# A change to a kernel

A Trainium2 kernel in raw Bass. Each change is traced through the code before it is run; then its result is given, and at the end why.

## The inputs

From the reference program:

~~~python
D_MODEL = 1024
BATCH = 1
SEQ = 256
DEPTH = 4
N_MIXERS = 3
HEAD_DIM = 64
ROT_DIM = HEAD_DIM // 4
ROPE_THETA = 500000.0
NORM_EPS = 1e-6
D_FF = 4 * D_MODEL
DIFF_HEADS = D_MODEL // (2 * HEAD_DIM)
DIFF_QK_WIDTH = DIFF_HEADS * 2 * HEAD_DIM
DIFF_V_DIM = 2 * HEAD_DIM
DIFF_IN = 2 * DIFF_QK_WIDTH + DIFF_HEADS * DIFF_V_DIM
DENSE_Q_BLOCK = 128
MOBA_HEADS = D_MODEL // HEAD_DIM
MOBA_BLOCK = 256
MOBA_TOPK = 3
MOBA_Q_CHUNK = 32
MOBA_IN = 3 * MOBA_HEADS * HEAD_DIM
SWA_HEADS = D_MODEL // HEAD_DIM
SWA_KV_HEADS = SWA_HEADS // 8
SWA_WINDOW = 128
SWA_Q_BLOCK = SWA_WINDOW
SWA_IN = (SWA_HEADS + 2 * SWA_KV_HEADS) * HEAD_DIM
N_DIFF = (DEPTH + 2) // 3
N_MOBA = (DEPTH + 1) // 3
N_SWA = DEPTH // 3
DEPTH_2 = 2
D_MIX = D_MODEL
CONV_WIDTH = D_MIX // 4
CONV_GROUPS = 4
CONV_K = 31
MLA_HEADS = 8
MLA_NOPE = 64
MLA_ROPE = 32
MLA_QK = MLA_NOPE + MLA_ROPE
MLA_V = 64
MLA_WIDTH = MLA_HEADS * MLA_V
Q_LORA = 768
KV_LORA = 256
ROPE_THETA_2 = 10000.0
Q_BLOCK = 128
def setup_inputs(seed=0):
    out = dict(first_inputs(seed))
    for name, value in second_inputs(seed + 1).items():
        if name != "x":
            out[name + "_2"] = value
    return out
def setup_inputs(seed=0):
    import zlib
    import numpy as np
    out = dict(_drawn_inputs(seed))
    spreads = {}
    factors = {'conv_b_2': 4.944,
     'conv_ln_g_2': 4.622,
     'conv_ln_b_2': 8.0,
     'conv_pw_b_2': 6.974,
     'q_norm_g_2': 8.0,
     'kv_norm_g_2': 3.597,
     'qk_q_g_2': 8.0,
     'qk_k_g_2': 8.0,
     'sg_ln_g_2': 8.0,
     'sg_ln_b_2': 8.0,
     'branch_norm_g_2': 2.853}
    for name, (base, spread) in spreads.items():
        noise = np.random.default_rng([zlib.crc32(name.encode()), seed]).standard_normal(out[name].shape)
        drawn = base * np.exp(spread * noise) if base else spread * noise
        out[name] = __import__('jax').numpy.asarray(drawn.astype(out[name].dtype))
    for name, factor in factors.items():
        out[name] = (out[name] * factor).astype(out[name].dtype)
    return out
~~~

## The kernel

This version passes the check below. Parts that the changes do not touch are left out, as marked.

~~~python
import math
from contextlib import ExitStack
import concourse.bass as bass
import numpy as np
from concourse import mybir
FP32 = mybir.dt.float32
FP32R = mybir.dt.float32r
INT32 = mybir.dt.int32
BF16 = mybir.dt.bfloat16
ALU = mybir.AluOpType
ACT = mybir.ActivationFunctionType
AXIS = mybir.AxisListType
P = 128
SEQ, D = 256, 1024
TT = SEQ // P
KT = D // P
FF = 4 * D
DEPTH, DEPTH_2 = 4, 2
HEAD = 64
# ... lines 20 to 32 left out
CW, SGW, MLAW = 256, 256, 512
# ... lines 34 to 37 left out
A0, GLU0, ZC0, CQ0, CKV0, KR0, ZM0, U0, V0, ZS0 = 0, 256, 512, 768, 1536, 1792, 1824, 2336, 2592, 2848
BLOCKS_2 = [("w_in_2", GLU0 - CW, KT, 512), ("w_in_2", CQ0 + 256, KT, 512), ("w_in_2", ZC0, KT, 512),
            ("w_in_2", CKV0, KT, KVL + ROPE2), ("w_in_2", U0, KT, 512), ("w_uq_2", 0, QL // P, 384), ("w_ukv_2", 0, KVL // P, 512),
            ("w_uq_2", 384, QL // P, 384), ("w_ukv_2", 512, KVL // P, 512), ("w_in_2", ZM0, KT, MLAW),
            ("w_in_2", ZS0, KT, SGW), ("conv_pw_w_2", 0, CW // P, CW)]
# ... lines 43 to 52 left out
ROWS_A = [("conv_w_2", DEPTH_2 * CONV_K * 2), ("conv_b_2", DEPTH_2 * 2)]
ROWS_B = [("attn_norm_g", DEPTH * KT), ("mlp_norm_g", DEPTH * KT), ("diff_subln_g", 2), ("norm_g_2", DEPTH_2 * KT),
          ("q_norm_g_2", DEPTH_2 * 6), ("kv_norm_g_2", DEPTH_2 * 2), ("branch_norm_g_2", DEPTH_2 * KT),
          ("sg_b_2", DEPTH_2 * 4), ("final_norm_g", KT), ("conv_ln_g_2", DEPTH_2 * 2),
          ("conv_ln_b_2", DEPTH_2 * 2)]
N_ROWS_A = sum(n for _, n in ROWS_A)
N_ROWS_B = sum(n for _, n in ROWS_B)
ROW_AT = {}
for _rows in (ROWS_A, ROWS_B):
    _at = 0
    for _name, _n in _rows:
        ROW_AT[_name] = _at
        _at += _n
SPREAD_2 = [("conv_pw_b_2", CW), ("sg_ln_g_2", SGW), ("sg_ln_b_2", SGW),
# ... lines 67 to 76 left out
    def one(self, k=1):
        self.n += k
        return self.sem, k
    def after(self, k=1):
        self.n += k
        return self.sem, self.n
    def now(self, back=0):
        return self.sem, self.n - back
# ... lines 85 to 108 left out
        self.vacant, self.filled, self.emptied = {}, {}, {}
# ... lines 110 to 125 left out
        self.emptied = [self.of[f"emptied{p}"] for p in range(10)]
# ... lines 127 to 130 left out
def build(nc, a, out):
    ctx = ExitStack()
    with ctx:
        def sb(name, shape, dt=FP32):
            return ctx.enter_context(nc.sbuf_tensor(name, shape, dt))
# ... lines 136 to 167 left out
        qkv = sb("qkv", [P, TT, IN_COLS])
# ... lines 169 to 174 left out
        colsB = sb("colsB", [P, N_ROWS_B])
# ... lines 176 to 178 left out
        wsg = sb("wsg", [P, DEPTH_2, 4, P])
        pos_i = sb("pos_i", [P, TT], INT32)
        pos = sb("pos", [P, TT])
        inv = sb("inv", [P, HALF])
        cos1 = sb("cos1", [P, TT, HALF])
        sin1 = sb("sin1", [P, TT, HALF])
        cs2 = sb("cs2", [P, 2, TT, HALF2])
        ang = sb("ang", [P, TT, HALF])
        turns_of = sb("turns_of", [P, TT, HALF])
        rope_tmp = sb("rope_tmp", [P, 4 * TT * 8 * HALF])
        lams = sb("lams", [P, 4])
        neglam = sb("neglam", [P, 2])
        ss = sb("ss", [P, 12])
        var = sb("var", [P, 12])
        lnv = sb("lnv", [P, 12])
        guess = sb("guess", [P, 12])
        fix = sb("fix", [P, 12])
        rstd = sb("rstd", [P, 12])
        ss16 = sb("ss16", [P, 32])
        lnv16 = sb("lnv16", [P, 32])
        guess16 = sb("guess16", [P, 32])
        fix16 = sb("fix16", [P, 32])
        var16 = sb("var16", [P, 32])
        rstd16 = sb("rstd16", [P, 32])
        mx = sb("mx", [P, 2, 2, 2])
        negm = sb("negm", [P, 2, 2, 2])
        snk = sb("snk", [P, 8, 2, 2])
        eps = sb("eps", [P, 2])
        gains_c = sb("gains_c", [P, DEPTH_2, 2])
        negr = sb("negr", [P, 16])
        floors = sb("floors", [P, HEAD_PAIRS, TT])
        sums = sb("sums", [P, 8, 2, 2])
# ... lines 211 to 216 stand in the diff
        def risen(part):
            return qkv[:, 1, part * 512:(part + 1) * 512].rearrange("p (j n) -> p j n", j=2)
        def risen_to(x, b, part):
            return x[:, b, part:part + 3:2, :]
        lamv = kfull[:, 0, 0:4 * P].rearrange("p (a n) -> p a n", a=4)
        conv_hi, conv_lo = (qkv_r[:, :, c:c + CW] for c in (GLU0, A0))
        pair = [ctx.enter_context(nc.psum_tensor(f"pair{i}", [P, 2, BANK], FP32)) for i in range(4)]
        sem_names = ["raw_loaded0", "raw_loaded1", "raw_loaded2", "hi_split", "lo_split", "block_used",
                     "filled0", "filled1", "filled2", "filled3", "filled4", "filled5", "filled6", "filled7", "filled8",
                     "filled9",
                     "emptied0", "emptied1", "emptied2", "emptied3", "emptied4", "emptied5", "emptied6", "emptied7", "emptied8",
                     "emptied9",
                     "x_loaded0", "x_loaded1", "first_loaded0", "first_loaded1", "first_loaded2", "first_loaded3", "second_loaded0", "second_loaded1", "params_loaded", "lambdas_loaded", "tables_loaded", "gains_first", "rows_loaded", "mixing_loaded", "gains_loaded", "spread_loaded",
                     "pool_step", "consts_made", "mixing_masked", "dve_step", "angles_ready", "sines_ready", "lams_summed", "lams_ready", "params_ready",
# ... lines 231 to 237 stand in the diff
        def slot(buf, s, T, w, at=0):
            return buf[:, s, at:at + T * w].rearrange("p (t n) -> p t n", t=T)
        def halves(n):
            return [slice(0, n // 2), slice(n // 2, n)]
        def first_part(i):
            n = KT * BANK // FIRST_PARTS
            return slice(i * n, (i + 1) * n)
        def block_plan():
            full, plan = KT * BANK, []
            for mixer in MIXERS:
                plan += [(halves(KT * w), 1 if mixer == "swa" else 2) for _, w in in_blocks(mixer)] + [(halves(full), 1)] * (2 + 2 * (FF // BANK))
            for _ in range(DEPTH_2):
                for group in IN_SLOT_2:
                    sizes = [BLOCKS_2[b][2] * BLOCKS_2[b][3] for b in group]
                    parts = halves(sizes[0]) if len(group) == 1 else [slice(0, sizes[0]), slice(sizes[0], sum(sizes))]
                    plan.append((parts, len(group)))
                plan += [(halves(full), 2), (halves(full), 1)]
            return plan
        def uses_before(blocks):
            uses = []
            for mixer in MIXERS:
                uses += [2] * (len(in_blocks(mixer)) + 2 + 2 * (FF // BANK))
            for _ in range(DEPTH_2):
                uses += [2 * len(group) for group in IN_SLOT_2] + [2, 2]
            return sum(uses[:blocks])
        def gain(name, layer, n=KT):
            at = ROW_AT[name] + layer * n
            return lambda kt: colsB[:, at + kt:at + kt + 1]
        def gain_latent(layer):
            q, kv = gain("q_norm_g_2", layer, 6), gain("kv_norm_g_2", layer, 2)
            return lambda kt: q(kt) if kt < 6 else kv(kt - 6)
# ... lines 269 to 273 left out
        def param2(name):
            at, n = SPREAD_AT[name]
            return spread[:, at:at + n]
        def lanes(ap, shape):
            return ap.to_broadcast(shape)
# ... lines 279 to 287 left out
        FIRST_PARTS = 4
# ... lines 289 to 470 left out
        def heads(mixer, hp, c):
            if mixer == "mla":
                return [(part[0:QK2, hp % 2, c, :], part[0:QK2, hp % 2, 2 + c, :]) for part in (qk_hi, qk_lo)]
            rows = slice(c * HEAD, (c + 1) * HEAD)
            if mixer != "swa":
                return [(part[rows, hp // 2 % 2, hp % 2, :], part[rows, hp // 2 % 2, 2 + hp % 2, :]) for part in (qk_hi, qk_lo)]
            k = hp // 4
            return [(part[rows, 0, hp % 4, :], part[rows, 1, k, :]) for part in (qk_hi, qk_lo)]
# ... lines 479 to 501 left out
        def y_tile(kt):
# ... lines 503 to 507 left out
            return lambda tt: qkv[:, tt, U0 + (kt - 6) * P:U0 + (kt - 5) * P]
        def branch(n):
            return [qkv[:, :, ZC0:ZC0 + CW], qbuf[:, :, 0:MLAW], qkv[:, :, U0:U0 + SGW]][n]
# ... lines 511 to 550 left out
        def _(act):
# ... lines 552 to 649 left out
            def exponentials(mixer, hp, done):
# ... lines 651 to 657 left out
                m.then_inc(*done)
# ... lines 659 to 822 left out
            def second(layer):
# ... lines 824 to 832 left out
                for step in scalar_steps():
# ... lines 834 to 836 left out
                    elif what == "glu":
                        act.wait_ge(*written[0])
                        act.activation(qkv[:, :, GLU0:GLU0 + CW], qkv[:, :, GLU0:GLU0 + CW], ACT.Sigmoid)\
# ... lines 840 to 851 left out
                    elif what == "shared":
                        act.wait_ge(*t["rstd_ready"].after())
                        kr = qkv[:, :, KR0:KR0 + ROPE2].unsqueeze(2)
                        act.activation(kfull[:, :, :].rearrange("p t (h d) -> p t h d", d=QK2)[:, :, :, NOPE:QK2],
                                       lanes(kr, [P, TT, H2, ROPE2]), ACT.Copy).then_inc(*t["shared_key_copied"].one())
# ... lines 857 to 860 left out
                    elif what == "conv_silu":
                        act.wait_ge(*t.filled[5].after())
                        g, b = gain("conv_ln_g_2", layer, 2), gain("conv_ln_b_2", layer, 2)
                        for ct in range(2):
                            m = act.activation(qkv[:, ct, 0:CW], pair_tile(5, ct), ACT.Silu, scale=g(ct), bias=b(ct))
                        m.then_inc(*t.emptied[5].one())
                        conv_read = t.emptied[5].now()
                        act.activation(qkv[:, :, ZC0:ZC0 + CW], qkv[:, :, ZC0:ZC0 + CW], ACT.Silu).then_inc(*t["zsilu_ready"].one())
# ... lines 869 to 883 left out
                    elif what == "gelu":
                        act.wait_ge(*written[4])
                        for c in (V0, U0):
                            act.activation(qkv[:, :, c:c + SGW], qkv[:, :, c:c + SGW], ACT.Gelu_apprx_tanh)\
                                .then_inc(*t["gelu_ready"].one())
                        act.preload_act_table_set(LOG_AND_EXP)
                    elif what == "conv_operand":
                        act.wait_ge(*conv_read)
                        act.activation(conv_hi, qkv[:, :, 0:CW], ACT.Copy).then_inc(*t["conv_hi_ready"].one())
                    elif what == "gates":
                        act.wait_ge(*written[10])
                        for c, w in ((ZS0, SGW), (ZM0, MLAW)):
# ... lines 896 to 905 left out
                    elif what == "branches":
                        act.wait_ge(*t["branches_ready"].after())
                        if n == 0:
                            sum_squares([branch(x)[:, tt, :] for x in (0, 2) for tt in range(TT)], 8,
                                        [ypad[:, ct, CONV_K - 1:] for ct in range(2)])
                            roots([(TT, CW), (TT, SGW)], 8)
# ... lines 912 to 928 left out
                if layer == DEPTH_2 - 1:
                    passed()
            def load_rows(tile_at, rows, base, sem):
                for name, n in rows:
                    v = a[name]
                    at = ROW_AT[name] - base
# ... lines 935 to 937 left out
            def late_columns(uses):
                act.wait_ge(*uses.filled["late"])
                act.activation(wsg[:, :, :, :].rearrange("p l g t -> p l (g t)"), pair[3][:, :, :], ACT.Copy)\
# ... lines 941 to 943 left out
                act.activation(colsB[:, N_FIRST:], pair[2][:, 1, 0:N_ROWS_B - N_FIRST], ACT.Copy).then_inc(*uses.empty("late_rows"))
# ... lines 945 to 954 left out
            act.activation(colsB[:, 0:N_FIRST], pair[2][:, 0, 0:N_FIRST], ACT.Copy).then_inc(*t.emptied[2].one())
# ... lines 956 to 969 left out
            for layer in range(DEPTH_2):
                second(layer)
        @block.tensor
        def _(pe):
# ... lines 974 to 1046 left out
            def accumulate(x_hi, x_lo, first, last, order, eighth=None, closing=False, operand=None, tiles=range(4), ending=False):
# ... lines 1048 to 1051 left out
                for u in some:
# ... lines 1053 to 1069 left out
                    elif ending and (n, f) == (1, 3):
                        m.then_inc(*t["last_tile"].one())
# ... lines 1072 to 1125 left out
            def score_products(mixer, hp):
                p = score_pair(mixer, hp)
                for rows, cols, keys in ((slice(P, 2 * P), slice(P, 3 * P), SEQ), (slice(0, P), slice(0, P), P)):
                    for i, j in ((0, 0), (0, 1), (1, 0)):
                        for c in range(2):
                            parts = heads(mixer, hp, c)
                            pe.matmul(pair[p][:, c, cols], parts[i][0][:, rows], parts[j][1][:, 0:keys],
# ... lines 1133 to 1368 left out
            def second(layer):
                for step in tensor_steps():
                    what, n = step[0], step[1]
                    if what == "in":
                        block_products(layer, n, step[2])
                    elif what == "conv_in":
                        free(0)
                        if layer == 0:
                            keep_busy(pair[0][:, 0, :], BUSY_CONV)
                        pe.wait_ge(*t["glu_ready"].after())
                        for ct in range(2):
                            for tt in range(TT):
                                m = pe.transpose(pair[0][:, 0, ct * SEQ + tt * P:ct * SEQ + (tt + 1) * P], conv_tile(ct)(tt),
                                                 ident[:, :])
                        m.then_inc(*t.filled[0].one())
                    elif what == "latents":
                        pe.wait_ge(*t.emptied[2].now(1))
                        pe.wait_ge(*t.emptied[3].now())
                        turn(range(0, 4), 0, latent_tile)
                        turn(range(4, 8), 1, latent_tile)
                    elif what == "conv_norm":
                        pe.wait_ge(*t["tap_added"].after(2 * CONV_K))
                        free(4)
                        conv_centred = t.emptied[4].now()
                        for ct in range(2):
                            for tt in range(TT):
                                m = pe.transpose(pair[1][:, 0, tt * CW + ct * P:tt * CW + (ct + 1) * P],
                                                 yacc[:, ct, tt * P:(tt + 1) * P], ident[:, :])
                        m.then_inc(*t.filled[4].one())
                    elif what == "conv_operand":
                        pe.wait_ge(*conv_centred)
                        turn(range(2), 5, conv_tile)
                    elif what == "pw":
# ... lines 1402 to 1408 stand in the diff
                                m = pe.matmul(pair[1][:, 1, tt * SGW + g * 64:tt * SGW + (g + 1) * 64], wsg[:, layer, g, :],
                                              qkv[:, tt, V0 + g * 64:V0 + (g + 1) * 64], start=True, stop=True)
                        m.then_inc(*t.filled[5].one())
                    elif what == "y":
                        pe.wait_ge(*t["y_ready"].after())
                        if n == 0:
                            turn(range(0, 2), 8, y_tile)
                            turn(range(2, 4), 9, y_tile)
                        else:
                            turn(range(4, 8), 0, y_tile)
                    elif what == "out":
                        if step[2] == 0:
                            turned(*((8, 9) if n == 0 else (0,)))
                        accumulate(xhi, xlo, n == 0, n == 1, BY_COLUMNS, step[2], n == 1 and layer < DEPTH_2 - 1,
                                   tiles=range(4 * n, 4 * n + 4), ending=n == 1 and layer == DEPTH_2 - 1)
                    elif what == "heads":
                        turn_head_pair(n)
                    else:
                        mix_tokens("mla", [step])
            def turn_late(uses):
                pe.wait_ge(sems["mixing_masked"], 1)
                pe.wait_ge(*uses.vacant["late"])
                for layer in range(DEPTH_2):
                    for g in range(4):
                        m = pe.transpose(pair[3][:, layer, g * P:(g + 1) * P], wsg[:, layer, g, :], ident[:, :])
                m.then_inc(*uses.fill("late"))
            def turn_late_rows(uses):
                pe.wait_ge(sems["rows_loaded"], 16 * (len(ROWS_A) + len(ROWS_B) - 1))
                pe.wait_ge(*uses.vacant["late_rows"])
                n = N_ROWS_B - N_FIRST
                pe.transpose(pair[2][:, 0, 0:N_ROWS_A], rows_taps, ident[:, :])
# ... lines 1440 to 1454 left out
            for layer in range(DEPTH_2):
# ... lines 1456 to 1458 left out
        def _(dve):
# ... lines 1460 to 1463 left out
            def chain(m):
                m.then_inc(*t["dve_step"].one())
                step()
# ... lines 1467 to 1503 left out
            def refined(dst, minus_half_x, y, factor):
                chain(dve.tensor_tensor(factor, minus_half_x, y, ALU.mult))
                chain(dve.tensor_tensor(factor, factor, y, ALU.mult))
                return dve.scalar_tensor_tensor(out=dst, in0=factor, scalar=1.5, in1=y, op0=ALU.add, op1=ALU.mult)
            def variances(widths, root=True, at=0):
# ... lines 1509 to 1511 left out
                for n, w in widths:
                    m = dve.tensor_scalar(var[:, at:at + n], ss[:, at:at + n], part / w, part * EPS, ALU.mult, ALU.add)
                    at += n
                if root:
                    chain(m)
# ... lines 1517 to 1519 left out
                else:
                    chain(m)
                    chain(dve.reciprocal(rstd[:, some], var[:, some]))
            def norm(g, add, root=True, waiting=1, launch=False, halves_apart=False):
                for n in range(2):
                    if add:
                        used(1)
                        add(n)
# ... lines 1528 to 1539 left out
            def rope(view, n, half, tables, place):
                shape = [P, TT, n, half]
                x1, x2 = view(0, half), view(half, 2 * half)
                c1, s2, c2, s1 = [lanes(table.unsqueeze(2), shape) for table in tables]
# ... lines 1544 to 1549 left out
                return dve.tensor_tensor(x2, tmp[2], tmp[3], ALU.add)
# ... lines 1551 to 1569 left out
            def row_shifts(mixer, hp):
# ... lines 1571 to 1575 left out
                if mixer == "swa":
                    dve.tensor_tensor(m, m, lanes(sinks8[:, 2 * hp:2 * hp + 2].unsqueeze(2), [P, 2, 2]), ALU.max)\
# ... lines 1578 to 1585 left out
                if mixer == "swa":
                    ins.then_inc(*t["dve_step"].one())
                    step()
                    ins = dve.tensor_tensor(snk[:, hp, :, :], negm[:, b, :, :],
                                            lanes(sinks[:, 2 * hp:2 * hp + 2].unsqueeze(2), [P, 2, 2]), ALU.add)
                ins.then_inc(*t["shift_ready"].one())
            def probs(hp, uses):
                b = hp % 2
                dve.wait_ge(*uses.emptied[f"scores{hp}"])
                chain(dve.reciprocal(rinv[:, hp, 1, :], sums[:, hp, 1, :]))
                chain(dve.scalar_tensor_tensor(out=rinv[:, hp, 0, :], in0=sums[:, hp, 0, :], scalar=neglam[:, t.lam:t.lam + 1],
                                               in1=rinv[:, hp, 1, :], op0=ALU.mult, op1=ALU.mult))
                for tt, cols in ((0, slice(0, P)), (1, slice(P, 3 * P))):
                    m = dve.scalar_tensor_tensor(out=sm[:, b, 0, cols], in0=sm[:, b, 1, cols], scalar=rinv[:, hp, 0, tt:tt + 1],
                                                 in1=sm[:, b, 0, cols], op0=ALU.mult, op1=ALU.add)
# ... lines 1601 to 1604 left out
            def normed_probs(hp):
                b = hp % 2
                chain(dve.reciprocal(rinv[:, hp, :, :], sums[:, hp, :, :]))
# ... lines 1608 to 1619 left out
            def outputs(mixer, q):
                p = outputs_at(q)
                pairs = slice(2 * q, 2 * q + 2)
                if mixer == "swa":
                    dve.wait_ge(*t["sink_ready"].after())
                    chain(dve.tensor_tensor(sums[:, pairs, :, :], sums[:, pairs, :, :], snk[:, pairs, :, :], ALU.add))
                divided_outputs(mixer, q, t.filled[p].after(), t.emptied[p].one())
            def divided_outputs(mixer, q, ready, done):
                pairs = slice(2 * q, 2 * q + 2)
                chain(dve.reciprocal(rinv[:, pairs, :, :], sums[:, pairs, :, :]))
                dve.wait_ge(*ready)
                for tt in range(TT):
                    src = pair[1][:, q % 2, :].rearrange("p (j t c d) -> p j t c d", j=2, t=TT, c=2)[:, :, tt]
                    m = dve.tensor_tensor(o_at(mixer, q)[:, tt, :].rearrange("p (j c d) -> p j c d", j=2, c=2), src,
                                          lanes(rinv[:, pairs, :, tt].unsqueeze(3), [P, 2, 2, V2]), ALU.mult)
                m.then_inc(*done)
# ... lines 1636 to 1693 left out
            def biased_results(n, done):
                c0, w = in_blocks("swa")[n]
                for tt in range(TT):
                    used(1)
                    m = dve.scalar_tensor_tensor(out=qkv[:, tt, c0:c0 + w], in0=pair[2 + n % 2][:, tt, 0:w],
                                                 scalar=rstd[:, tt:tt + 1], in1=swab[:, c0:c0 + w], op0=ALU.mult, op1=ALU.add)
                m.then_inc(*done)
            def rotated_keys():
                chain(rotate_heads(D, 2))
# ... lines 1703 to 1707 left out
            def mix_swa():
                uses, written = None, {}
                for what, n, *_ in swa_vector_steps():
# ... lines 1711 to 1733 left out
                    elif what == "outputs":
                        pairs = slice(2 * n, 2 * n + 2)
                        dve.wait_ge(*t["sink_ready"].after())
                        chain(dve.tensor_tensor(sums[:, pairs, :, :], sums[:, pairs, :, :], snk[:, pairs, :, :], ALU.add))
# ... lines 1738 to 1743 left out
            def roots16(n, w, at=0, more=EPS):
                some = slice(at, at + n)
                chain(dve.tensor_scalar(var16[:, some], ss16[:, some], -0.5 / w, -0.5 * more, ALU.mult, ALU.add))
                dve.wait_ge(*t["guess16_ready"].after())
                return refined(rstd16[:, some], var16[:, some], guess16[:, some], fix16[:, some])
            def add_out(n):
                cols = slice(n * BANK, (n + 1) * BANK)
                dve.tensor_tensor(h[:, :, cols], pair[2 + n][:, :, :], h[:, :, cols], ALU.add).then_inc(*t.emptied[2 + n].one())
            def add_mlp(n):
                cols = slice(n * BANK, (n + 1) * BANK)
                for tt in range(TT):
                    m = dve.scalar_tensor_tensor(out=h[:, tt, cols], in0=pair[2 + n][:, tt, :], scalar=rstd[:, tt:tt + 1],
                                                 in1=h[:, tt, cols], op0=ALU.mult, op1=ALU.add)
                m.then_inc(*t.emptied[2 + n].one())
            def mlp():
                def up(j):
                    if t["alo_written"].n:
                        dve.wait_ge(*t["alo_written"].now())
                    for part in range(2):
                        used(1)
                        dve.wait_ge(*t["small_copied"].after())
                        dve.tensor_tensor(rising(part), pair[part][:, :, 0:SEQ], rising(part), ALU.add)\
# ... lines 1766 to 1786 left out
            def statistics(src):
                for tt in range(TT):
                    m = dve.bn_stats(bn6[:, tt, :], src(tt))
                chain(m)
# ... lines 1791 to 1793 left out
            def normalize(src, dst, centred):
                dve.wait_ge(*t["var_ready"].now())
                chain(dve.tensor_scalar(var[:, 6:6 + TT], bn2[:, :, 1], EPS, -0.5, ALU.add, ALU.mult))
                dve.wait_ge(*t["guess_ready"].after())
                some = slice(6, 6 + TT)
                chain(refined(rstd[:, some], var[:, some], guess[:, some], fix[:, some]))
# ... lines 1800 to 1802 left out
            def convolve(layer, taps):
                at = layer * CONV_K * 2
                for k in taps:
                    for half in range(2):
                        w, y = colsA[:, at + 2 * k + half:at + 2 * k + half + 1], ypad[:, half, k:k + SEQ]
                        if k == 0:
                            bias = ROW_AT["conv_b_2"] + 2 * layer + half
                            m = dve.tensor_scalar(yacc[:, half, :], y, w, colsA[:, bias:bias + 1], ALU.mult, ALU.add)
                        else:
                            dve.wait_ge(*t["tap_added"].now(1))
                            m = dve.scalar_tensor_tensor(out=yacc[:, half, :], in0=y, scalar=w, in1=yacc[:, half, :],
                                                         op0=ALU.mult, op1=ALU.add)
# ... lines 1815 to 1818 left out
            def sum_heads(n, g):
# ... lines 1820 to 1822 left out
                dve.tensor_reduce(ss16[:, at:at + 8], squares, AXIS.X, ALU.add).then_inc(*t["sum16_ready"].one())
# ... lines 1824 to 1827 left out
            def prepare(n, g):
                at, x = 16 * n + 8 * g, heads_of(n, g)
                dve.wait_ge(*t["sum16_ready"].now())
                if n == 0:
                    chain(roots16(8, 1, at, QK2 * EPS))
                    chain(dve.tensor_scalar(negr[:, at:at + 8], rstd16[:, at:at + 8], -1.0, None, ALU.mult))
                    return
                chain(roots16(8, QK2, at))
                r = rstd16[:, at:at + 8].rearrange("p (t h) -> p t h", t=TT).unsqueeze(3)
                dve.tensor_tensor(x, x, lanes(r, [P, TT, H2 // 2, QK2]), ALU.mult).then_inc(*t["k_ready"].one())
# ... lines 1838 to 1847 left out
            def conv_turned(tt):
                return pair[1][:, 0, tt * CW:(tt + 1) * CW]
            def mixing_values(tt):
                return qkv[:, tt, V0:V0 + SGW]
# ... lines 1852 to 1857 left out
            def second(layer):
# ... lines 1859 to 1864 left out
                if layer == 0:
                    chain(dve.memset(ypad[:, :, 0:CONV_K - 1], 0.0))
                for what, n, *rest in vector_steps():
# ... lines 1868 to 1870 left out
                    elif what == "glu":
                        dve.wait_ge(*t["sig_ready"].after())
                        dve.tensor_tensor(qkv[:, :, A0:A0 + CW], qkv[:, :, A0:A0 + CW], qkv[:, :, GLU0:GLU0 + CW], ALU.mult)\
# ... lines 1874 to 1886 left out
                    elif what == "conv_norm":
                        normalize(conv_turned, qkv[:, :, 0:CW], t.emptied[4])
# ... lines 1889 to 1892 left out
                        sum_heads(n, rest[0])
                    elif what == "prep":
                        prepare(n, rest[0])
                    elif what == "heads":
                        heads_lo(layer, n)
                    elif what == "conv_operand":
                        t.filled[5].n += 1
                        t.emptied[5].n += 1
                        dve.wait_ge(*t["conv_hi_ready"].after())
                        dve.tensor_tensor(conv_lo, qkv[:, :, 0:CW], conv_hi.bitcast(FP32), ALU.subtract).then_inc(*t["conv_lo_ready"].one())
                    elif what == "pw":
                        used()
                        for tt in range(TT):
                            m = dve.tensor_tensor(yacc[:, tt, :], pair[3][:, tt, 0:CW], param2("conv_pw_b_2"), ALU.add)
                        m.then_inc(*t.emptied[3].one())
                        pw_done = t.emptied[3].now()
                    elif what == "branch_mla":
                        for q in range(2):
                            dve.wait_ge(*t.emptied[outputs_at(q)].now())
                        dve.wait_ge(*t["zsilu_ready"].now())
                        dve.tensor_tensor(qbuf[:, :, 0:MLAW], qbuf[:, :, 0:MLAW], qkv[:, :, ZM0:ZM0 + MLAW], ALU.mult)\
                            .then_inc(*t["branches_ready"].one())
                    elif what == "branch_gates":
                        dve.wait_ge(*pw_done)
                        dve.wait_ge(*t["zsilu_ready"].after(3))
                        chain(dve.tensor_tensor(qkv[:, :, ZC0:ZC0 + CW], qkv[:, :, ZC0:ZC0 + CW], yacc[:, :, :], ALU.mult))
                        dve.tensor_tensor(qkv[:, :, U0:U0 + SGW], qkv[:, :, U0:U0 + SGW], qkv[:, :, ZS0:ZS0 + SGW], ALU.mult)\
                            .then_inc(*t["branches_ready"].one())
                    elif what == "v_stats":
                        dve.wait_ge(*t["gelu_ready"].after(2))
                        statistics(mixing_values)
                    elif what == "v_norm":
# ... lines 1925 to 1938 stand in the diff
                            for tt in range(TT):
                                at = (8 if n == 0 else 2) + 2 * i + tt
                                m = dve.tensor_scalar(branch(x)[:, tt, :], branch(x)[:, tt, :], rstd[:, at:at + 1], None, ALU.mult)
                        m.then_inc(*t["y_ready"].one())
                    elif what == "y":
                        g = gain_branch(layer)
                        if n == 0:
                            turn_split(range(0, 2), 8, g)
                            turn_split(range(2, 4), 9, g)
                        else:
                            turn_split(range(4, 8), 0, g)
                    elif what == "out_results":
                        passed()
                    elif what == "split":
                        split((n,))
                    else:
                        mix_tokens("mla", [(what, n, *rest)])
            t.filled[2].n += 1
            dve.wait_ge(*t.emptied[2].after())
            def late_parameters(uses):
                dve.wait_ge(sems["tables_loaded"], 16 * TABLES)
                dve.tensor_scalar(sinks8[:, :], sinks[:, :], 1.0 / SCALE["swa"], None, ALU.mult).then_inc(*t["dve_step"].one())
                dve.wait_ge(*uses.emptied["late_rows"])
                own, of_final = (slice(ROW_AT[name], ROW_AT[name] + KT) for name in ("norm_g_2", "final_norm_g"))
                dve.tensor_tensor(colsB[:, own], colsB[:, own], colsB[:, of_final], ALU.mult).then_inc(*t["params_ready"].one())
                for i, init in enumerate(LAMBDA_INIT.values()):
                    at = ROW_AT["diff_subln_g"] + i
                    dve.tensor_scalar(subg[:, i:i + 1], colsB[:, at:at + 1], 1.0 - init, None, ALU.mult)\
                        .then_inc(*t["params_ready"].one())
            def sum_lambdas():
                dve.wait_ge(sems["lambdas_loaded"], 16 * len(LAMBDAS))
                for n in range(2):
                    m = dve.tensor_tensor(lamv[:, 2 * n, :], lamv[:, 2 * n, :], lamv[:, 2 * n + 1, :], ALU.mult)
                chain(m)
                for n in range(2):
                    m = dve.tensor_reduce(lams[:, 2 * n:2 * n + 2], lamv[:, 2 * n, :].rearrange("p (s d) -> p s d", d=HEAD),
                                          AXIS.X, ALU.add)
                m.then_inc(*t["lams_summed"].one())
            def angles():
                dve.wait_ge(sems["params_loaded"], 16 * PARAMS)
                chain(dve.tensor_copy(pos[:, :], pos_i[:, :]))
                for tt in range(TT):
                    m = dve.tensor_scalar(ang[:, tt, :], inv[:, :], pos[:, tt:tt + 1], None, ALU.mult)
                chain(m)
                chain(dve.tensor_scalar(turns_of[:, :, :], ang[:, :, :], 1.0 / (2 * math.pi), ROUND, ALU.mult, ALU.add))
                chain(dve.tensor_scalar(turns_of[:, :, :], turns_of[:, :, :], -ROUND, None, ALU.add))
                for part in TURN_PARTS:
                    chain(dve.scalar_tensor_tensor(out=ang[:, :, :], in0=turns_of[:, :, :], scalar=-part, in1=ang[:, :, :],
                                                   op0=ALU.mult, op1=ALU.add))
                chain(dve.tensor_scalar(cos1[:, :, :], ang[:, :, :], math.pi / 2, None, ALU.add))
                chain(dve.tensor_scalar(turns_of[:, :, :], cos1[:, :, :], math.pi, -2 * math.pi, ALU.is_gt, ALU.mult))
                chain(dve.tensor_tensor(cos1[:, :, :], cos1[:, :, :], turns_of[:, :, :], ALU.add))
                dve.tensor_scalar(sin1[:, :, :], ang[:, :, :], PI_BELOW, -PI_BELOW, ALU.min, ALU.max).then_inc(*t["dve_step"].one())
                dve.tensor_scalar(cos1[:, :, :], cos1[:, :, :], PI_BELOW, -PI_BELOW, ALU.min, ALU.max).then_inc(*t["angles_ready"].one())
            def lambdas():
                dve.wait_ge(*t["lams_ready"].after())
                chain(dve.tensor_tensor(neglam[:, :], lams[:, 2:4], lams[:, 0:2], ALU.subtract))
                for n, layer in enumerate(LAMBDA_INIT):
                    dve.tensor_scalar(neglam[:, n:n + 1], neglam[:, n:n + 1], -LAMBDA_INIT[layer], None, ALU.add)\
# ... lines 1998 to 2013 left out
            for layer in range(DEPTH_2):
# ... lines 2015 to 2017 left out
            dve.wait_ge(*t["last_tile"].after())
            for tt in range(TT):
                if tt == TT - 1:
                    used(1)
                m = dve.tensor_tensor(h[:, tt, BANK:D], pair[3][:, tt, :], h[:, tt, BANK:D], ALU.add)
                if tt < TT - 1:
                    m.then_inc(*t["last_added"].one())
            m.then_inc(*t.emptied[3].one())
        @block.sync
        def _(sp):
# ... lines 2028 to 2051 left out
            def first_loads(w_in):
                rows, kts = D // FIRST_PARTS, KT // FIRST_PARTS
                for i in range(FIRST_PARTS):
                    for half, c0 in enumerate(in_columns(0)):
                        sp.dma_start(slot(raw, 0, KT, BANK)[:, i * kts:(i + 1) * kts, half * 256:(half + 1) * 256],
                                     tiles(w_in[i * rows:(i + 1) * rows, c0:c0 + 256])).then_inc(*t[f"first_loaded{i}"].one(16))
                t.block += 1
            def second_loads(w_in):
                sp.wait_ge(sems["first_loaded1"], 32)
                rows, kts = D // 2, KT // 2
                for i in range(2):
                    for half, c0 in enumerate(in_columns(1)):
                        sp.dma_start(slot(raw, 1, KT, BANK)[:, i * kts:(i + 1) * kts, half * 256:(half + 1) * 256],
                                     tiles(w_in[i * rows:(i + 1) * rows, c0:c0 + 256])).then_inc(*t[f"second_loaded{i}"].one(16))
# ... lines 2066 to 2101 left out
            for layer in range(DEPTH_2):
# ... lines 2103 to 2105 left out
                load([tiles(w_out[0:CW, :]), tiles(w_out[CW + MLAW:D, :])], 4, D)
                load(tiles(w_out[CW:CW + MLAW, :]), 4, D)
            sp.wait_ge(sems["emptied2"], emptied_by_layer[-1][2])
            sp.dma_start(out[0][:, 0:BANK].rearrange("(t p) n -> p t n", p=P), h[:, :, 0:BANK]).then_inc(*t["stored"].one(16))
            for tt in range(TT):
                if tt < TT - 1:
                    sp.wait_ge(*t["last_added"].after())
                else:
                    sp.wait_ge(sems["emptied3"], emptied_by_layer[-1][3])
                sp.dma_start(out[0][tt * P:(tt + 1) * P, BANK:D], h[:, tt, BANK:D]).then_inc(*t["stored"].one(16))
            sp.wait_ge(*t["stored"].now())
        @block.gpsimd
        def _(pool):
            t = tallies()
            pool.memset(ident[:, :], 0.0).then_inc(*t["pool_step"].one())
            pool.memset(ident_b[:, :], 0.0).then_inc(*t["pool_step"].one())
            pool.memset(causal[:, :], 0.0).then_inc(*t["pool_step"].one())
            pool.memset(band[:, :], 0.0).then_inc(*t["pool_step"].one())
            pool.memset(eps[:, 1:2], QK2 * EPS).then_inc(*t["pool_step"].one())
            pool.memset(gains_c[:, :, :], 1.0).then_inc(*t["pool_step"].one())
            pool.memset(eps[:, 0:1], EPS).then_inc(*t["consts_made"].one())
            pool.wait_ge(*t["pool_step"].now())
            pool.affine_select(out=ident[:, :], in_=ident[:, :], compare_op=ALU.not_equal, fill=1.0, base=0,
                               pattern=[[-1, P]], channel_multiplier=1).then_inc(*t["consts_made"].one())
            pool.affine_select(out=ident_b[:, :], in_=ident_b[:, :], compare_op=ALU.not_equal, fill=1.0, base=0,
                               pattern=[[-1, P]], channel_multiplier=1).then_inc(*t["consts_made"].one())
            for m in (causal, band):
                for at in (0, 2 * P):
                    pool.affine_select(out=m[:, at:at + P], in_=m[:, at:at + P], compare_op=ALU.is_ge, fill=NEG, base=0,
                                       pattern=[[-1, P]], channel_multiplier=1).then_inc(*t["consts_made"].one())
            pool.affine_select(out=band[:, P:2 * P], in_=band[:, P:2 * P], compare_op=ALU.is_gt, fill=NEG, base=0,
                               pattern=[[1, P]], channel_multiplier=-1).then_inc(*t["consts_made"].one())
            pool.dma_start(pos_i[:, :], a["positions"][0].rearrange("(t p) -> p t", p=P),
                           allow_slow_non_contiguous=True).then_inc(*t["params_loaded"].one(16))
            pool.dma_start(inv[:, :], a["inv_freq"].partition_broadcast(P)).then_inc(*t["params_loaded"].one(16))
            pool.wait_ge(sems[f"first_loaded{FIRST_PARTS - 1}"], 32)
            for n, key in enumerate(LAMBDAS):
                pool.dma_start(lamv[:, n, :], a[key].rearrange("s d -> (s d)").partition_broadcast(P))\
                    .then_inc(*t["lambdas_loaded"].one(16))
            pool.wait_ge(sems["raw_loaded2"], 32)
            for layer in range(DEPTH_2):
                pool.dma_start(wsg[:, layer, :, :], a["sg_w_2"][layer].rearrange("g t s -> t g s"))\
                    .then_inc(*t["mixing_loaded"].one(16))
# ... lines 2149 to 2155 stand in the diff
                pool.dma_start(cs2[:, n, :, :], a[key].rearrange("(t p) n -> p t n", p=P)).then_inc(*t["tables_loaded"].one(16))
            for n, key in enumerate(["qk_q_g_2", "qk_k_g_2"]):
                pool.dma_start(gains_c[0:NOPE, :, n], a[key][:, 0:NOPE].rearrange("l d -> d l"),
                               allow_slow_non_contiguous=True).then_inc(*t["tables_loaded"].one(16))
            pool.wait_ge(sems["block_used"], 2 * sum(len(in_blocks(m)) + 2 + 2 * (FF // BANK) for m in MIXERS[:3]))
            pool.dma_start(fing, a["final_norm_g"].partition_broadcast(P)).then_inc(*t["gains_loaded"].one(16))
            for layer in range(DEPTH_2):
                if layer == 0:
                    pool.wait_ge(sems["h_ready"], TT)
                else:
                    for p in (2, 3):
                        pool.wait_ge(sems[f"emptied{p}"], emptied_by_layer[layer - 1][p])
                for name, _ in SPREAD_2:
                    pool.dma_start(param2(name), a[name][layer].partition_broadcast(P)).then_inc(*t["spread_loaded"].one(16))
                pool.wait_ge(*t["tables_loaded"].now())
                pool.wait_ge(*t["spread_loaded"].now())
                for which, name in enumerate(["qk_q_g_2", "qk_k_g_2"]):
                    for i, (table, part) in enumerate(((0, 0), (1, 1), (0, 1), (1, 0))):
# ... lines 2174 to 2186 stand in the diff
        "conv_pw_w_2", "conv_pw_b_2", "q_norm_g_2", "w_uq_2", "kv_norm_g_2", "w_ukv_2", "qk_q_g_2", "qk_k_g_2", "sg_ln_g_2",
        "sg_ln_b_2", "sg_w_2", "sg_b_2", "branch_norm_g_2", "w_out_2"]
def _tables():
    f = np.float32
    inv1 = f(ROPE_THETA) ** (-np.arange(0, 2 * HALF, 2, dtype=f) / f(2 * HALF))
    inv2 = f(10000.0) ** (-np.arange(HALF2, dtype=f) / f(HALF2))
    angle = np.arange(SEQ, dtype=f)[:, None] * inv2[None, :].astype(f)
    return {"inv_freq": inv1.astype(f), "cos_2": np.cos(angle).astype(f), "sin_2": np.sin(angle).astype(f)}
def kernel(**inputs):
    import concourse.bacc as _bacc
    from concourse.bass_utils import run_bass_kernel_spmd as _run
    nc = _bacc.Bacc("TRN2", target_bir_lowering=False, num_devices=1)
    arrays, args = {}, {}
    for name, v in [(n, inputs[n]) for n in _INS] + list(_tables().items()):
        v = np.ascontiguousarray(v)
        arrays[f"in_{name}"] = v
        args[name] = nc.dram_tensor(f"in_{name}", v.shape, mybir.dt.from_np(v.dtype), kind="ExternalInput").ap()
    result = nc.dram_tensor("result", (1, SEQ, D), FP32, kind="ExternalOutput").ap()
    build(nc, args, result)
    r = _run(nc, [arrays], core_ids=[0])
    return r.results[0]["result"]
~~~

## The check

Each version is built for the chip and then run in the instruction-level simulator with its race detector on. The run must end, and the outputs must be finite and agree with the reference within bounds. A version can fail by a data race, a semaphore race, a deadlock, NaN or inf, wrong values, a read of memory that it has not written, or a refusal by the build. The simulator fills memory that was never written with NaN and refuses most reads of bytes that still belong to an earlier tile. The race detector takes semaphore waits and drains, with what follows from them, as order. Queue order serves between TensorE's matmuls and transposes, except in the row-tile case below; on another engine it does not order a compute instruction's write after an earlier compute instruction's read, whatever the distance. It also counts as data races, when nothing orders them, two engines on one PSUM bank and 32-partition quadrant, reads included; two matmuls from different row tiles of one tiling mode into one bank and quadrant; and two Pool instructions in which different Q7 cores both read or both write the same 16 partitions, the cores being counted from each operand's start partition. A wait on an engine's compute instruction covers its earlier compute instructions. Most reads of SBUF or PSUM bytes last written under another tensor's name are refused, padding included.

## Change 1, to the kernel above

~~~diff
--- before.py
+++ after.py
@@ -211,6 +211,8 @@
         rinv = sb("rinv", [P, 8, 2, 2])
         bn6 = sb("bn6", [P, TT, 6])
         bn2 = sb("bn2", [P, TT, 2])
+        wsum = sb("wsum", [P, DEPTH_2 * 4])
+        shifted = sb("shifted", [P, TT, SGW])
         flat_sm, flat_pT = (x[:, :, :, :].rearrange("p a b c -> p (a b c)") for x in (sm, pT))
         def rising(part):
             return qkv[:, 0, part * 512:(part + 1) * 512].rearrange("p (j n) -> p j n", j=2)
@@ -231,7 +233,7 @@
                      "xhi_written", "bank_split", "squares_summed", "var_ready", "log_taken", "guess_ready", "rstd_ready", "sum16_ready", "guess16_ready",
                      "small_copied", "squared", "ahi_written", "alo_written", "roped", "heads_hi", "shift_ready", "sink_ready", "floors_ready", "outputs_squared", "p_ready", "rstd16_ready", "h_ready",
                      "sig_ready", "glu_ready", "channels_ready", "tap_added", "rope_tables", "gains_turned", "shared_key_copied", "heads_squared", "conv_hi_ready", "conv_lo_ready", "zsilu_ready", "q_ready", "k_ready", "k_turned", "gelu_ready",
-                     "v_centred", "vln_ready", "branches_ready", "y_ready", "last_tile", "last_added", "stored"]
+                     "v_centred", "u_scaled", "branches_ready", "y_ready", "last_tile", "last_added", "stored"]
         sems = {n: ctx.enter_context(nc.semaphore(n)) for n in sem_names}
         def tallies():
             return Tallies(sems)
@@ -1402,7 +1404,7 @@
                         pe.wait_ge(*t["conv_lo_ready"].after())
                         block_products(layer, PW_BLOCK, None)
                     elif what == "sgu_mix":
-                        pe.wait_ge(*t["vln_ready"].after())
+                        pe.wait_ge(*t["v_centred"].after())
                         free(5)
                         for tt in range(TT):
                             for g in range(4):
@@ -1925,14 +1927,12 @@
                         normalize(mixing_values, qkv[:, :, V0:V0 + SGW], t["v_centred"])
                     elif what == "sgu_gate":
                         dve.wait_ge(*t.filled[5].after())
-                        for g in range(4):
-                            u = qkv[:, :, U0 + g * 64:U0 + (g + 1) * 64]
-                            at = ROW_AT["sg_b_2"] + layer * 4 + g
-                            mixed = pair[1][:, 1, :].rearrange("p (t n) -> p t n", t=TT)[:, :, g * 64:(g + 1) * 64]
-                            m = dve.scalar_tensor_tensor(out=u, in0=mixed, scalar=colsB[:, at:at + 1], in1=u,
-                                                         op0=ALU.add, op1=ALU.mult)
-                        m.then_inc(*t.emptied[5].one())
+                        dve.wait_ge(*t["u_scaled"].after())
+                        u = qkv[:, :, U0:U0 + SGW]
+                        mixed = pair[1][:, 1, :].rearrange("p (t n) -> p t n", t=TT)
+                        dve.tensor_tensor(u, mixed, u, ALU.mult).then_inc(*t.emptied[5].one())
                         dve.wait_ge(*t.emptied[5].now())
+                        chain(dve.tensor_tensor(u, u, shifted[:, :, :], ALU.add))
                     elif what == "branches":
                         variances([(TT, CW), (TT, SGW)] if n == 0 else [(TT, MLAW)], at=8 if n == 0 else 2)
                         for i, x in enumerate((0, 2) if n == 0 else (1,)):
@@ -2149,7 +2149,16 @@
             pool.wait_ge(*t["mixing_loaded"].now())
             pool.affine_select(out=wsg[:, :, :, :].rearrange("p l g s -> p (l g) s"),
                                in_=wsg[:, :, :, :].rearrange("p l g s -> p (l g) s"), compare_op=ALU.is_ge, fill=0.0, base=0,
-                               pattern=[[0, DEPTH_2 * 4], [-1, P]], channel_multiplier=1).then_inc(*t["mixing_masked"].one())
+                               pattern=[[0, DEPTH_2 * 4], [-1, P]], channel_multiplier=1).then_inc(*t["pool_step"].one())
+            pool.wait_ge(*t["pool_step"].now())
+            rows = wsg[:, :, :, :].rearrange("p l g s -> p (l g) s")
+            folded = shifted[:, :, :].rearrange("p t (a n) -> p (t a) n", n=64)
+            pool.tensor_tensor(folded, rows[:, :, 0:64], rows[:, :, 64:P], ALU.add).then_inc(*t["mixing_masked"].one())
+            pool.wait_ge(*t["mixing_masked"].now())
+            for n in (32, 16, 8, 4, 2):
+                pool.tensor_tensor(folded[:, :, 0:n], folded[:, :, 0:n], folded[:, :, n:2 * n], ALU.add).then_inc(*t["pool_step"].one())
+                pool.wait_ge(*t["pool_step"].now())
+            pool.tensor_tensor(wsum[:, :].unsqueeze(2), folded[:, :, 0:1], folded[:, :, 1:2], ALU.add).then_inc(*t["pool_step"].one())
             pool.dma_start(sinks[:, :], a["swa_sinks"][0].partition_broadcast(P)).then_inc(*t["tables_loaded"].one(16))
             pool.dma_start(swab[:, :], a["swa_b_in"][0].partition_broadcast(P)).then_inc(*t["tables_loaded"].one(16))
             for n, key in enumerate(["cos_2", "sin_2"]):
@@ -2174,13 +2183,21 @@
                         g = param2(name)[:, NOPE + part * HALF2:NOPE + (part + 1) * HALF2]
                         pool.tensor_tensor(cs2g[:, which, i, :, :], cs2[:, table, :, :], lanes(g.unsqueeze(1), [P, TT, HALF2]), ALU.mult)\
                             .then_inc(*t["rope_tables"].one())
-                def gain_and_bias(x, gain_name, bias_name, done):
-                    pool.tensor_tensor(x, x, lanes(param2(gain_name).unsqueeze(1), [P, TT, CW]), ALU.mult)\
-                        .then_inc(*t["pool_step"].one())
-                    pool.wait_ge(*t["pool_step"].now())
-                    pool.tensor_tensor(x, x, lanes(param2(bias_name).unsqueeze(1), [P, TT, CW]), ALU.add).then_inc(*done.one())
-                pool.wait_ge(*t["v_centred"].after())
-                gain_and_bias(qkv[:, :, V0:V0 + SGW], "sg_ln_g_2", "sg_ln_b_2", t["vln_ready"])
+                shift, gain2 = param2("sg_ln_b_2"), param2("sg_ln_g_2")
+                at = ROW_AT["sg_b_2"] + layer * 4
+                four = shift.rearrange("p (g n) -> p g n", g=4)
+                pool.tensor_tensor(four, four, lanes(wsum[:, layer * 4:layer * 4 + 4].unsqueeze(2), [P, 4, 64]), ALU.mult)\
+                    .then_inc(*t["pool_step"].one())
+                pool.wait_ge(*t["pool_step"].now())
+                pool.tensor_tensor(four, four, lanes(colsB[:, at:at + 4].unsqueeze(2), [P, 4, 64]), ALU.add)\
+                    .then_inc(*t["pool_step"].one())
+                pool.wait_ge(*t["pool_step"].now())
+                u = qkv[:, :, U0:U0 + SGW]
+                pool.wait_ge(*t["gelu_ready"].after(2))
+                pool.tensor_tensor(shifted[:, :, :], u, lanes(shift.unsqueeze(1), [P, TT, SGW]), ALU.mult)\
+                    .then_inc(*t["pool_step"].one())
+                pool.wait_ge(*t["pool_step"].now())
+                pool.tensor_tensor(u, u, lanes(gain2.unsqueeze(1), [P, TT, SGW]), ALU.mult).then_inc(*t["u_scaled"].one())
 _INS = ["x", "positions", "attn_norm_g", "mlp_norm_g", "diff_w_in", "diff_w_out", "diff_lam_q1", "diff_lam_k1", "diff_lam_q2",
         "diff_lam_k2", "diff_subln_g", "moba_w_in", "moba_w_out", "swa_w_in", "swa_b_in", "swa_sinks", "swa_w_out",
         "mlp_w_up", "mlp_w_down", "final_norm_g", "norm_g_2", "w_in_2", "conv_w_2", "conv_b_2", "conv_ln_g_2", "conv_ln_b_2",
~~~

### Trace

1. Hunks in order.
 - SBUF gains `wsum` [P, 8] and `shifted` [P, 2, 256], 32 + 2048 bytes a partition.
 - The semaphore `vln_ready` becomes `u_scaled`.
 - PE's `sgu_mix` waits on `v_centred`.
 - DVE's `sgu_gate` becomes one multiply from PSUM `pair[1][:, 1, :]` and one add of `shifted`.
 - Pool sums the rows of `wsg` after the mask. `mixing_masked` moves from the mask to the first fold.
 - Pool's per-layer tail edits `spread`, reads `colsB`, fills `shifted` and scales U in `qkv`.

2. Algebra. The old form is u * (W(v*g + b) + s), with g and b per channel, and s and W's row sum r per row and group. That equals (u*g) * (Wv) + u * (b*r + s). In the new code `four` becomes b*r + s, `shifted` becomes u*four, U becomes u*g, and DVE forms U*mixed + `shifted`. `shifted` takes u before U is scaled, with a `pool_step` wait between the two. The terms agree.

3. Row sums. `wsg` is loaded by "g t s -> t g s", so partition t holds row t with s along the free dimension. The mask keeps t - s >= 0, and the sum over s is therefore the masked row sum. `folded` is [P, 8, 64], because 2*256 = 8*64. The first fold adds columns 0:64 and 64:128. Then n = 32 adds 32:64 into 0:32, n = 8 adds 8:16 into 0:8, and n = 2 adds 2:4 into 0:2. The last instruction adds columns 0 and 1 into `wsum[:, :].unsqueeze(2)`, [P, 8, 1]. Entry layer*4 + g matches the slice `wsum[:, layer * 4:layer * 4 + 4]`. Both token tiles use the same W, as the `sgu_mix` matmuls do with `wsg[:, layer, g, :]`, so one sum serves both.

4. Could ACT overwrite `wsg` with its transpose while Pool still reads it? Only the first fold reads `rows`, and that fold carries `mixing_masked`. PE's `turn_late` waits `sems["mixing_masked"], 1`, and ACT's copy waits for PE's `filled["late"]`. The mask precedes the fold by `pool.wait_ge(*t["pool_step"].now())`. So PE sees masked rows and ACT writes after the read.

5. Fold hazards. Each in-place add is followed by a wait on its own increment, and the first by `mixing_masked.now()`, value 1. The final add reads `folded` and has no wait after it. The next write to `shifted` is the product with u, after two `pool_step` waits whose counts include that add. The write after that read is ordered.

6. Is the read of `wsum` in layer 0 ordered after its write? The writer is the final add, with `pool_step` but no immediate wait. The reader is `pool.tensor_tensor(four, four, lanes(wsum...` , and the next `pool_step` wait comes only after it. Queue order on Pool proves little: the Trainium skill's GPSIMD page says that consecutive Pool instructions are no barrier between cores. It adds that core k serves partitions 16k to 16k+15 of every instruction and starts the next when its share is done. Writer and reader both start at partition 0, so each core reads only sums it made itself, with no cross-core flow.

7. Is there also a wait on the path? After the final add Pool issues the `sinks`, `swab`, `cs2` and `gains_c` DMAs with `tables_loaded`. Before the reader it executes `pool.wait_ge(*t["tables_loaded"].now())`. Those are Pool instructions later than the add, and by the check's wording a wait on an engine's compute instruction covers its earlier compute instructions. Whether this coverage extends to a DMA's completion is not settled by the printed lines. Eight `rope_tables` products also lie between. This is the weakest place in the change.

8. `colsB[:, at:at + 4]` is now read by Pool. The `sg_b_2` column starts at 32+32+2+16+12+4+16 = 114, and ACT writes these columns. DVE waits `uses.emptied["late_rows"]` in `late_parameters`, where it also prepares `sinks8`, which `row_shifts` reads in the swa mixer. Pool has waited for `block_used` through the first three mixers, the swa one included, and for `h_ready`. The call site and the `block_used` increments are left out, but the swa work that must precede that count follows DVE's wait. The read is late enough on what is shown.

9. `spread` is edited in place. `spread_loaded.now()` precedes the first edit and each layer reloads it. The layer-1 reload waits for `emptied2` and `emptied3` of layer 0. Those come from the results of the output product, after DVE's `u_scaled` wait, which covers all earlier Pool compute instructions. The edit and the gain read touch separate ranges, `sg_ln_b_2` and `sg_ln_g_2`.

10. U. ACT writes V and then U with two `gelu_ready` increments. Pool waits `.after(2)`, 2 in layer 0 and 4 in layer 1. Pool reads U into `shifted`, waits, and writes U with `u_scaled`. DVE waits `filled[5]` and `u_scaled` before reading. The layer-1 write of `shifted` follows DVE's layer-0 read through the `emptied` waits. No shown line touches U between GELU and the gate.

11. V. DVE's `normalize` gives one `v_centred` increment per layer, as the old Pool wait `.after()` counted; the incrementing lines are left out. PE now waits on the same count with its own tally. Pool no longer writes V, so PE reads what DVE wrote.

12. Gate. `mixed` is [P, 2, 256] from one bank of 512 fp32, and it is the only PSUM input of the multiply. DVE releases bank 5, waits on `emptied[5].now()`, then adds `shifted` and chains. `branch_gates` therefore reads the finished U. Pool touches only SBUF.

13. Progress. Pool's tail waits on `gelu_ready`, which ACT produces from the input products. PE's `sgu_mix` needs no step of Pool's tail in the same layer, and DVE waits for Pool's `u_scaled`, which depends on nothing after the gate. No cycle appears. The removed `vln_ready` had its wait and increment removed together in the printed lines.

14. Weighing. Values, shapes and cross-engine waits hold. The riskiest access is the layer-0 read of `wsum` with no direct `pool_step` wait. It is closed most plausibly by `pool.wait_ge(*t["tables_loaded"].now())` on later Pool instructions, together with each core reading only its own partitions. If that does not count as order, a data race would be reported. The forecast is a pass, with that reservation.

Verdict before the run: it passes the check (chance of passing: 62 in 100).

### Result

The version failed with a data race.

~~~text
RaceCondition: Single-core race (core 0)
READ(wsum) without proper synchronization with prior op WRITE(wsum) which is Pool instruction #35, but this READ is only synchronized with Pool instructions through #34.
Prior Instruction I-13349 :  PL TensorTensor wait:S[pool_step]>=12 out=[dt.float32@wsum_set:[[8, 128], [1, 8]]] in=[dt.float32@shifted_set:[[512, 128], [64, 8]], dt.float32@shifted_set+1:[[512, 128], [64, 8]]] op=AluOpType.add  update:S[pool_step]++1
Current Instruction I-13374 :  PL TensorTensor out=[dt.float32@spread_set+512:[[960, 128], [1, 256]]] in=[dt.float32@spread_set+512:[[960, 128], [1, 256]], dt.float32@wsum_set:[[8, 128], [1, 4], [0, 64]]] op=AluOpType.mult  update:S[pool_step]++1
~~~

## Trying a fix

Steps 6, 7 and 14 named this access: Pool instruction #35 writes `wsum`, and I-13374 reads it while synchronized only through #34. The later `tables_loaded` wait supplied no such order. The repair must await #35's own `pool_step` increment; waiting directly after the write serves both layers.

~~~diff
--- before.py
+++ after.py
@@ -2160,4 +2160,5 @@
                 pool.wait_ge(*t["pool_step"].now())
             pool.tensor_tensor(wsum[:, :].unsqueeze(2), folded[:, :, 0:1], folded[:, :, 1:2], ALU.add).then_inc(*t["pool_step"].one())
+            pool.wait_ge(*t["pool_step"].now())
             pool.dma_start(sinks[:, :], a["swa_sinks"][0].partition_broadcast(P)).then_inc(*t["tables_loaded"].one(16))
             pool.dma_start(swab[:, :], a["swa_b_in"][0].partition_broadcast(P)).then_inc(*t["tables_loaded"].one(16))
~~~

The new wait names the count that the final add itself raises, so both layers' reads of `wsum` follow its completion. It needs nothing from another engine, so no cycle can form, and no count or space changes. The remaining risk is a fault that this race hid, such as Pool's read of `colsB`, whose order rests partly on left-out lines, or the values of the rewritten gate. A pass is the likelier outcome. Chance of passing: 84 in 100.

The patched version passed the check.

The run confirms the cause and the order that the new wait supplies; the patched version was not run on a chip. The patch cures the fault with one wait. It also holds back the issue of the `sinks` DMA and of those after it until the final add is done. A wait just before the first read of `wsum` in the layer loop would be another place to mend. The "must" before the run was too strong: a wait there on the `rope_tables` count would also do, because a wait on a later Pool compute instruction covers the add.

## Why change 1 failed

The deciding rule comes from the check: on Pool, queue order does not order a read after a write, so a wait or an explicit drain has to cover the writer. The kernel before the change had no `wsum`, and its `gain_and_bias` waited on `pool_step` between its product and its add. Harm on a chip is unclear: both operands start at partition 0, so each core reads sums that it made itself.

The trace in hindsight. Step 6 found the exact pair and noted that the next `pool_step` wait comes only after the read, then turned to core ownership, which the check does not accept as order for a read after a write.

Step 7 stretched "a wait on an engine's compute instruction covers its earlier compute instructions" to `tables_loaded`, whose increments are `.one(16)` on `dma_start`. That wait is on a transfer, not on a Pool compute instruction. The Trainium skill's DMA page says that the DMA's engines post those increments as data lands, so they say nothing of the earlier add. Step 14 then rested the pass on what step 7 had called unsettled.

Counting would have shown the gap. Six memsets, the mask and five looped adds bring `pool_step` to 12, and the final add raises it to 13. Between that add and the read, no printed Pool wait is for 13. `spread_loaded` counts transfers too; `block_used` and `h_ready` are likely raised by other engines, in lines left out; and Pool does not wait in the printed lines for its own `rope_tables` products.

Step 5's count is right for `shifted`, since the wait for 14 precedes its next write.

To carry over. When a chain of Pool instructions with a wait after each is added, check that, before the last one's result is read, there is also a wait on its own count or on that of a later Pool compute instruction, or an explicit drain. A wait on a DMA issued after it does not stand in for that wait.
